# A change to a kernel

A Trainium2 kernel in Tile. Each change is traced through the code before it is run; then its result is given, and at the end why.

## The inputs

From the reference program:

~~~python
D_MODEL = 1024
BATCH = 1
SEQ = 512
DEPTH = 2
HEAD_DIM = 64
NSA_HEADS = 8
NSA_KV_GROUPS = 1
NSA_HPG = NSA_HEADS // NSA_KV_GROUPS
SB_HEADS = 4
SB_HEAD_DIM = 128
ROPE_THETA = 500000.0
ROT_DIM = HEAD_DIM // 4
CMP_BLOCK = 32
CMP_STRIDE = 16
CMP_HIDDEN = 256
SEL_BLOCK = 64
SEL_TOP_N = 8
WINDOW = 512
Q_BLOCK = 128
D_FF = 4 * D_MODEL
RMS_EPS = 1e-6
NSA_W = NSA_HEADS * HEAD_DIM
KV_W = NSA_KV_GROUPS * HEAD_DIM
SB_W = SB_HEADS * SB_HEAD_DIM
IN_W = NSA_W + 6 * KV_W + 3 * NSA_HEADS + 3 * SB_W + 2 * D_MODEL
GRID_W = 64
CTX_LEN = 256
N_MIXERS = 2
D_FF_2 = 4 * D_MODEL
N_MOD = 6
NORM_EPS = 1e-6
MLA_HEADS = 8
MLA_NOPE = 128
MLA_ROPE = 64
MLA_V = 128
MLA_Q_RANK = 384
MLA_KV_RANK = 256
ROPE_BASE = 10000.0
GLA_HEADS = 4
GLA_DK = D_MODEL // 2 // GLA_HEADS
GLA_DV = D_MODEL // GLA_HEADS
GLA_GATE_RANK = 16
GLA_TAU = 16.0
GLA_CHUNK = 64
_drawn_inputs = setup_inputs
def setup_inputs(seed=0):
    out = dict(first_inputs(seed))
    for name, value in second_inputs(seed + 1).items():
        if name != "x":
            out[name + "_2"] = value
    return out
def setup_inputs(seed=0):
    import zlib
    import numpy as np
    out = dict(_drawn_inputs(seed))
    spreads = {}
    factors = {'ctx_2': 2.671,
     'norm_g_2': 5.792,
     'mla_g_q_2': 8.0,
     'mla_g_kv_2': 8.0,
     'gla_b_gate_2': 6.349,
     'gla_g_o_2': 8.0}
    for name, (base, spread) in spreads.items():
        noise = np.random.default_rng([zlib.crc32(name.encode()), seed]).standard_normal(out[name].shape)
        drawn = base * np.exp(spread * noise) if base else spread * noise
        out[name] = jnp.asarray(drawn.astype(out[name].dtype))
    for name, factor in factors.items():
        out[name] = (out[name] * factor).astype(out[name].dtype)
    return out
~~~

## The kernel

This version passes the check below. Parts that the changes do not touch are left out, as marked.

~~~python
import math
from contextlib import ExitStack
from fractions import Fraction
import numpy as np
import concourse.bass as bass
import concourse.tile as tile
from concourse import mybir
from concourse.masks import make_identity
F32 = mybir.dt.float32
F32R = mybir.dt.float32r
I32 = mybir.dt.int32
AF = mybir.ActivationFunctionType
# ... lines 13 to 15 left out
P = 128
# ... lines 17 to 23 left out
SQK = 12
# ... lines 25 to 32 left out
class Stream:
    def __init__(self, n):
        self.n = n
        self.sl = [slice(a, a + 256) for a in range(0, n, 256)]
        self.all = slice(0, n)
        self.x = self.y = self.ht = self.r = self.acc = None
        self.chain = {}
class Builder:
# ... lines 41 to 51 left out
        self.wp = pool("wp", 2)
# ... lines 53 to 56 left out
        self.mm = pool("mm", 2, space=PSUM)
        self.sp = pool("sp", 4, space=PSUM)
        self.tp = pool("tp", 2, space=PSUM)
    def t(self, pool, shape, dt=F32, tag=None, bufs=None):
        self.n += 1
        kw = {}
        if tag is not None:
            kw["tag"] = tag
        if bufs is not None:
            kw["bufs"] = bufs
        return pool.tile(shape, dt, name=f"{tag or 'c'}_{self.n}", **kw)
    def ps(self, shape=(P, 512), dt=F32, pool=None, tag="mm"):
# ... lines 69 to 91 left out
        S.chain[sl.start] = gen
# ... lines 93 to 99 left out
    def ready(self, S, sl, ahead=True):
# ... lines 101 to 112 left out
    def act(self, out, in_, func, **kw):
# ... lines 114 to 118 left out
        elif func in (AF.Exp, AF.Ln) and self.table is not None:
# ... lines 120 to 128 left out
    def split(self, x, h, l):
        i = self.nc.scalar.copy(h, x).ins
        self.nc.vector.tensor_tensor(l, x, h.bitcast(F32), op=ALU.subtract)
        return i
    def wload(self, ap, both=False, pool=None, raws=(), after=()):
# ... lines 134 to 139 left out
        for a, b in ((0, hk), (hk, kt)):
            if a < b:
# ... lines 142 to 150 left out
                for x in range(a, b, step):
# ... lines 152 to 156 left out
                    e.tensor_tensor(l[:, x:z], raw[:, x - a:z - a], h[:, x:z].bitcast(F32), op=ALU.subtract)
        return h, l
    def wload_turned(self, ap, w):
# ... lines 160 to 163 left out
        h, lo = (o.rearrange("p k (b a e) -> p k b a e", a=2, b=2) for o in w)
        for b in range(2):
            nc.scalar.copy(h[:, :, b], x[:, :, :, b])
            nc.gpsimd.tensor_tensor(lo[:, :, b], x[:, :, :, b], h[:, :, b].bitcast(F32), op=ALU.subtract)
    def mac3(self, ps, wh, wl, mh, ml, first, last):
        nc = self.nc
        nc.tensor.matmul(ps, wh, mh, start=first, stop=False)
        nc.tensor.matmul(ps, wl, mh, start=False, stop=False)
        nc.tensor.matmul(ps, wh, ml, start=False, stop=last)
# ... lines 173 to 175 left out
    def feat_steps(self, out, ht, w, ms, sl, pool=None):
        ps = (self.ps(pool=self.sp, tag="s") if pool else self.ps())[:ms.stop - ms.start, :sl.stop - sl.start]
        out.append(ps)
        kt = len(ht)
        for k in range(kt):
            h, lo = ht[k]
            self.mac3(ps, w[0][:, k, ms], w[1][:, k, ms], h[:, sl], lo[:, sl], k == 0, k == kt - 1)
            yield
    def tok_steps(self, out, ht, w, n, i, pool=None):
        nc = self.nc
        ps = (self.ps(pool=self.sp, tag="s") if pool else self.ps())[:, :n]
        out.append(ps)
        sl = slice(i * P, (i + 1) * P)
        kt = len(ht)
        for k in range(kt):
            h, lo = ht[k]
            nc.tensor.matmul(ps, h[:, sl], w[0][:, k, :n], start=k == 0, stop=False)
            nc.tensor.matmul(ps, h[:, sl], w[1][:, k, :n], start=False, stop=False)
            nc.tensor.matmul(ps, lo[:, sl], w[0][:, k, :n], start=False, stop=k == kt - 1)
            yield
    def feat_major(self, *a):
        out = []
        for _ in self.feat_steps(out, *a):
            pass
        return out[0]
# ... lines 201 to 207 left out
        self.act(r, ps, AF.Ln, scale=1.0 / dim, bias=self.eps)
# ... lines 209 to 211 left out
    def inv_rms_cols(self, acc, dim, col, ps=None):
        nc = self.nc
        ps = (self.ps(pool=self.sp, tag="s") if ps is None else ps)[:, :2]
# ... lines 215 to 217 left out
        self.act(col, ps, AF.Ln, scale=1.0 / dim, bias=self.eps)
# ... lines 219 to 221 left out
    def total(self, acc, ps=None, first=True, last=True):
        if ps is None:
            ps = self.ps(pool=self.sp, tag="s")[:, :acc.shape[-1]]
        self.nc.tensor.matmul(ps, self.ones, acc, start=first, stop=last)
# ... lines 226 to 232 left out
    def add_sq(self, acc, x, first, s=None, eng=None):
        nc = self.nc
        if first:
            nc.scalar.activation(acc, x, AF.Square)
        else:
            if s is None:
                s = self.t(self.rp, [P, 256], F32, tag="sq", bufs=1)[:, :x.shape[-1]]
            nc.scalar.activation(s, x, AF.Square)
# ... lines 241 to 250 left out
    def new_parts(self, S):
        S.ht = [self.hpair(S.n) for _ in range(KT)]
    def scratch(self, S, k, sl):
        if S.y is not None:
            return S.y[:, k, sl]
        return self.t(self.tmp, [P, 512], F32, tag="t")[:, :256]
    def sum_sq(self, S, k, sl, ps):
        q = self.scratch(S, k, sl)
        self.nc.scalar.activation(q, S.x[:, k, sl], AF.Square)
        return self.total(q, ps, k == 0, k == KT - 1)
    def prep_plain(self, S, sl, gs, steps):
        nc = self.nc
        ps = None
        for k in steps:
            h, lo = (p[:, sl] for p in S.ht[k])
            x, g = S.x[:, k, sl], gs[:, k:k + 1]
            nc.scalar.activation(h, x, AF.Copy, scale=g)
            nc.vector.scalar_tensor_tensor(lo, x, g, h.bitcast(F32), op0=ALU.mult, op1=ALU.subtract)
# ... lines 269 to 271 left out
    def prep_mod(self, S, sl, gs, sh, steps):
        nc = self.nc
        ps = None
# ... lines 275 to 279 left out
        for k in range(KT):
            h, lo = (p[:, sl] for p in S.ht[k])
# ... lines 282 to 284 left out
            nc.vector.scalar_tensor_tensor(lo, t, sh[:, k:k + 1], h.bitcast(F32), op0=ALU.add, op1=ALU.subtract)
            yield
    def r_cols(self, r, sl, rc, first=0):
# ... lines 288 to 310 left out
        ps = self.ps(pool=self.tp, tag="tp")
# ... lines 312 to 317 left out
        ps = self.ps(pool=self.tp, tag="tp")
# ... lines 319 to 350 left out
        nc.gpsimd.memset(self.visb, 0.0)
        nc.gpsimd.affine_select(out=self.visb, in_=self.visb, pattern=[[P, 4], [-16, 32]], base=-31,
                                channel_multiplier=1, compare_op=ALU.is_ge, fill=-1e30)
        self.vis = self.t(c, [P, 4, 32], F32, tag="vis")
        nc.gpsimd.memset(self.vis, 1.0)
        nc.gpsimd.affine_select(out=self.vis, in_=self.vis, pattern=[[P, 4], [-16, 32]], base=-31,
                                channel_multiplier=1, compare_op=ALU.is_ge, fill=0.0)
        with self.tc.tile_pool(name="vec", bufs=1, reuse_waits="tile") as vp:
            self.rope_tables(vp)
            v2 = self.t(vp, [P, P], F32, tag="v2")
            nc.gpsimd.memset(v2, 0.0)
            row = 0
            self.vrow = {}
            for name, pat in (("ada_b_2", "l (k p) -> (l k) p"), ("mla_g_q_2", "l (k p) -> (l k) p"),
                              ("mla_g_kv_2", "l (k p) -> (l k) p"), ("gla_g_o_2", "l (k p) -> (l k) p"),
                              ("c_2", "l (k p) -> (l k) p"), ("c_ctx_2", "(k p) -> k p")):
                v = self.i[name].rearrange(pat, p=P)
                nc.sync.dma_start(v2[row:row + v.shape[0]], v)
                self.vrow[name] = row
                row += v.shape[0]
            self.g2 = self.t(c, [P, P], F32, tag="g2")
            ps = self.ps(pool=self.tp, tag="tp")
            nc.tensor.transpose(ps[:, :P], v2, self.ident)
            nc.scalar.copy(self.g2, ps[:, :P])
            self.sc = self.t(c, [P, 2, 8], F32, tag="sc")
            e = self.t(vp, [P, 16], F32, tag="silu")
            r0 = self.vrow["c_2"]
            cc = self.g2[:, r0:r0 + 16]
            nc.vector.tensor_scalar(e, cc, -1.0, 80.0, op0=ALU.mult, op1=ALU.min)
            self.act(e, e, AF.Exp)
            nc.vector.tensor_scalar(e, e, 1.0, None, op0=ALU.add)
            nc.vector.reciprocal(e, e)
            nc.vector.tensor_tensor(self.sc.rearrange("p a k -> p (a k)"), cc, e, op=ALU.mult)
    def vcol(self, name, k):
        c = self.vrow[name] + k
        return self.g2[:, c:c + 1]
    def rope_tables(self, vp):
        nc = self.nc
        ang = self.t(vp, [P, 4, 8], F32, tag="ang")
        for j, f in enumerate(ROPE_FREQ):
            nc.vector.tensor_scalar(ang[:, :, j], self.pos, f, None, op0=ALU.mult)
        x = self.t(vp, [P, 3, 4, 8], F32, tag="x3")
        n2 = self.t(vp, [P, 4, 8], F32, tag="n2")
        n1 = self.t(vp, [P, 4, 8], F32, tag="n1")
        tt = self.t(vp, [P, 4, 8], F32, tag="tt")
        big = 1.5 * 2.0 ** 23
        ts, stt = nc.vector.tensor_scalar, nc.vector.scalar_tensor_tensor
        ts(n2, ang, 2.0 ** -20, big, op0=ALU.mult, op1=ALU.add)
        ts(n2, n2, -big, None, op0=ALU.add)
        stt(tt, n2, -(2.0 ** 20), ang, op0=ALU.mult, op1=ALU.add)
        ts(n1, tt, 2.0 ** -10, big, op0=ALU.mult, op1=ALU.add)
        ts(n1, n1, -big, None, op0=ALU.add)
        stt(x[:, 0], n1, -(2.0 ** 10), tt, op0=ALU.mult, op1=ALU.add)
        (a20, b20), (a10, b10) = C20, C10
        ts(x[:, 1], n1, a10, None, op0=ALU.mult)
        ts(x[:, 2], n2, a20, None, op0=ALU.mult)
        xf = x.rearrange("p a b c -> p (a b c)")
        kk = self.t(vp, [P, 96], F32, tag="kk")
        def reduce(v, k):
            ts(k, v, 1.0 / (2 * math.pi), big, op0=ALU.mult, op1=ALU.add)
            ts(k, k, -big, None, op0=ALU.add)
            for piece in TWO_PI:
                stt(v, k, -piece, v, op0=ALU.mult, op1=ALU.add)
        reduce(xf, kk)
        s = self.t(vp, [P, 32], F32, tag="s32")
        nc.vector.tensor_tensor(s, xf[:, 0:32], xf[:, 32:64], op=ALU.add)
        nc.vector.tensor_tensor(s, s, xf[:, 64:96], op=ALU.add)
        stt(s, n1.rearrange("p a b -> p (a b)"), b10, s, op0=ALU.mult, op1=ALU.add)
        stt(s, n2.rearrange("p a b -> p (a b)"), b20, s, op0=ALU.mult, op1=ALU.add)
        reduce(s, kk[:, :32])
        c2 = self.t(vp, [P, 32], F32, tag="c32")
        ts(c2, s, math.pi / 2, -2 * math.pi, op0=ALU.is_gt, op1=ALU.mult)
        stt(c2, s, math.pi / 2, c2, op0=ALU.add, op1=ALU.add)
        lim = 3.1415925
        ts(s, s, lim, -lim, op0=ALU.min, op1=ALU.max)
        ts(c2, c2, lim, -lim, op0=ALU.min, op1=ALU.max)
        self.cos = self.t(self.const, [P, 4, 8], F32, tag="cos")
        self.sin = self.t(self.const, [P, 4, 8], F32, tag="sin")
        self.act(self.sin.rearrange("p a b -> p (a b)"), s, AF.Sin)
        self.act(self.cos.rearrange("p a b -> p (a b)"), c2, AF.Sin)
# ... lines 431 to 449 stand in the diff
            y = S.y[:, m, sl]
            if c == 0:
                nc.scalar.copy(y, ps)
            else:
                nc.vector.tensor_tensor(y, y, ps, op=ALU.add)
            if last:
                self.add_sq(S.acc[:, sl], y, m == 0, None, nc.gpsimd if sl.start and m < KT - 1 else nc.vector)
        w = []
        for u in range(2):
            w.append(self.wload(wv[:, 4 * c:4 * c + 4, u * 512:(u + 1) * 512]))
            if not last:
                for m in range(4):
                    for S, ht in zip(streams, parts):
                        put(S, 4 * u + m, S.all, self.feat_major(ht, w[u], slice(m * P, (m + 1) * P), S.all, m % 2))
                        self.tick()
        if last:
            for S, ht in zip(streams, parts):
                for sl in S.sl:
                    end = tail(S, sl) if tail and sl is S.sl[-1] else None
                    for m in range(KT):
                        ms = slice((m % 4) * P, (m % 4 + 1) * P)
                        put(S, m, sl, self.feat_major(ht, w[m // 4], ms, sl))
                        if m:
                            self.tick(LAST_TICKS[self.stage])
                        if end:
                            next(end)
                    if end:
                        self.settle()
                    self.chain(S, sl, end or finish(S, sl))
    def out_proj(self, w, streams, parts, finish):
        nc = self.nc
        self.stage += 1
        wv = w.rearrange("(k p) n -> p k n", p=P)
        part = dict(zip(streams, parts))
        def group(S, sl, w, m):
            ps = self.feat_major(part[S], w, slice((m % 2) * P, (m % 2 + 1) * P), sl)
            n = sl.stop - sl.start
            nc.scalar.copy(S.y[:, m, sl], ps)
            self.add_sq(S.acc[:, sl], ps, m == 0, self.t(self.tmp, [P, 512], F32, tag="t")[:, :n],
                        nc.gpsimd if m < 4 or sl.start and m < KT - 1 else nc.vector)
        unit = lambda u: self.wload(wv[:, :, u * 256:(u + 1) * 256])
        for u in range(2):
            w = unit(u)
            for m in range(2 * u, 2 * u + 2):
                for S in streams:
                    group(S, S.all, w, m)
        w = [unit(2), unit(3)]
        for S in streams:
            for sl in S.sl:
                for m in range(4, KT):
                    group(S, sl, w[m // 2 - 2], m)
                    if m > 4:
                        self.tick(OUT_TICKS[self.stage])
                self.chain(S, sl, finish(S, sl))
    def out_proj_rest(self, w, S, G, finish):
        nc = self.nc
        self.stage += 1
        wv = w.rearrange("(k p) n -> p k n", p=P)
        wb = self.wload(wv[:, :, 768:1024])
        wa = self.wload(wv[:, 6:8, 0:768])
        for i, sl in enumerate(S.sl):
            for n, m in enumerate((6, 7, 0, 1, 2, 3, 4, 5)):
                y = S.y[:, m, sl]
                if m < 6:
                    ps = self.feat_major(G.parts[6:8], wa, slice(m * P, (m + 1) * P), sl)
                    nc.vector.tensor_tensor(y, ps, G.y[m][i], op=ALU.add)
                else:
                    ps = self.feat_major(G.parts, wb, slice((m - 6) * P, (m - 5) * P), sl)
                    nc.scalar.copy(y, ps)
                self.add_sq(S.acc[:, sl], y, n == 0, self.t(self.tmp, [P, 512], F32, tag="t")[:, :256],
                            nc.gpsimd if n < 4 else nc.vector)
                if n or i:
                    self.tick(OUT_TICKS[self.stage])
            self.chain(S, sl, finish(S, sl))
    def mlp(self, w1, w2, streams, pool, finish, bg=None, tail=None):
        v1 = w1.rearrange("(k p) n -> p k n", p=P)
        v2 = w2.rearrange("(k p) n -> p k n", p=P)
        hid = {}
        def first(c):
            for S in streams:
                nb = 16 if len(streams) == 1 else 12
                hid[c, S] = [(self.t(pool, [P, S.n], F32R, tag=f"hid{S.n}", bufs=nb),
                              self.t(pool, [P, S.n], F32R, tag=f"hid{S.n}", bufs=nb)) for _ in range(4)]
            w = []
            for u in range(2):
                if bg is not None:
                    next(bg, None)
                    next(bg, None)
                w.append(self.wload(v1[:, :, c * 512 + u * 256:c * 512 + (u + 1) * 256], c == 0 and self.stage < 3))
                if c:
                    for m in range(2):
                        for S in streams:
                            part(w, c, S, S.all, 2 * u + m)
            if c == 0:
                for S in streams:
                    for sl in S.sl:
                        self.ready(S, sl)
                        for m in range(4):
# ... lines 548 to 556 stand in the diff
                first(c + 1)
            if bg is not None:
                for _ in range(BG):
                    next(bg, None)
            self.second(v2, c, c == 7, [hid.pop((c, S)) for S in streams], streams, finish, tail)
        if bg is not None:
            for _ in bg:
                pass
    def gn(self, blk, l, i):
        c = blk * 64 + (l * 4 + i) * 8
        return self.g1[:, c:c + 8]
    def load_x(self, S, pool):
        nc = self.nc
        xt = []
        for i in range(4):
            if i == 2:
                self.norm_vectors()
                self.first = self.first_w(0, 512)
            a = self.t(pool, [P, D], F32, tag="xt", bufs=4)
            nc.sync.dma_start(a, self.i["x"][0, i * P:(i + 1) * P, :])
            xt.append(a)
        def steps(sl):
            i0 = sl.start // P
            for k in range(0, KT, 2):
                ps = self.ps(pool=self.tp, tag="tp")
                for kk in range(2):
                    for i in range(2):
                        c = (2 * kk + i) * P
                        nc.tensor.transpose(ps[:, c:c + P], xt[i0 + i][:, (k + kk) * P:(k + kk + 1) * P], self.ident)
                e = nc.scalar.copy if k % 4 else nc.vector.tensor_copy
                e(S.x[:, k:k + 2, sl], ps.rearrange("p (k n) -> p k n", k=2))
                yield k
                yield k + 1
        return steps
    def rope(self, src, dst, i, nh, pool):
        nc = self.nc
        x = src[:, :, 0:16].rearrange("p h (b e) -> p h b e", b=2)
        o = dst[:, :, 0:16].rearrange("p h (b e) -> p h b e", b=2)
        cos = self.cos[:, i, :][:, None, :].to_broadcast([P, nh, 8])
        sin = self.sin[:, i, :][:, None, :].to_broadcast([P, nh, 8])
        a = self.t(pool, [P, nh, 2, 8], F32, tag="ropea")
        b = self.t(pool, [P, nh, 2, 8], F32, tag="ropeb")
        for q in range(2):
            nc.vector.tensor_tensor(a[:, :, q], x[:, :, q], cos, op=ALU.mult)
            nc.vector.tensor_tensor(b[:, :, q], x[:, :, 1 - q], sin, op=ALU.mult)
        nc.vector.tensor_tensor(o[:, :, 0], a[:, :, 0], b[:, :, 0], op=ALU.subtract)
        nc.vector.tensor_tensor(o[:, :, 1], a[:, :, 1], b[:, :, 1], op=ALU.add)
    def first_w(self, l, c):
        w_in = self.i["w_in"][l].rearrange("(k p) n -> p k n", p=P)
        return self.wload(w_in[:, :, c:c + 256], True)
    def nsa_keys(self, l, S, w_in, N, pool, kp, between):
        nc = self.nc
        w0 = self.first or self.first_w(l, 512)
        wq = None if self.first else self.first_w(l, 0)
        self.first = None
        N.kth = self.t(pool, [P, 2, 512], F32R, tag="kth", bufs=1)
        N.ktl = self.t(pool, [P, 2, 512], F32R, tag="ktl", bufs=1)
        N.vsp = self.t(pool, [P, 4, 2, 2, 64], F32R, tag="vsp", bufs=1)
        k2 = self.t(kp, [P, 512], F32, tag="k2", bufs=1)
        v2 = self.t(kp, [P, 512], F32, tag="v2", bufs=1)
        N.gates = self.t(pool, [P, 4, 24], F32, tag="gates", bufs=1)
        N.qf = [self.t(pool, [P, 512], F32, tag="qf", bufs=4) for _ in range(4)]
        rc8 = self.t(pool, [P, 4], F32, tag="rc8", bufs=1)
        rc = S.rc
        kvs = []
        N.next, N.raw = 2, [self.cmp_raw(l, N, n) for n in range(2)]
        def query(w, u, i):
            ps = self.tok_major(S.ht, w, 256, i, u == 0)
            N.last = [nc.scalar.activation(N.qf[i][:, u * 256:(u + 1) * 256], ps, AF.Copy, scale=rc8[:, i:i + 1]).ins]
        def turn_cmp(i):
            sl = slice(i * P, (i + 1) * P)
            pt = self.ps(pool=self.tp, tag="tp")
            nc.tensor.transpose(pt[:, :P], kvs[i][:, 0:P], self.ident)
            o = 1 if i == 0 else 0
            for q, dst in ((0, k2), (64, v2)):
                nc.scalar.copy(dst[0:64, sl], pt[q:q + 64, :P])
                nc.vector.tensor_copy(dst[64:128, i * P - 1 + o:(i + 1) * P - 1], pt[q:q + 64, o:P])
        def keys(i):
            kvf = kvs[i]
            kv4 = kvf[:, 128:384].rearrange("p (t x d) -> p t x d", t=2, x=2)
# ... lines 637 to 641 left out
            self.split(vv, N.vsp[:, i, :, 0], N.vsp[:, i, :, 1])
# ... lines 643 to 648 left out
        def turn_keys(i, kd):
# ... lines 650 to 653 left out
            self.split(pt[:, :256].rearrange("p (t q) -> p t q", t=2), N.kth[:, :, sl], N.ktl[:, :, sl])
        nc.vector.memset(k2[64:128, 511:512], 0.0)
        nc.vector.memset(v2[64:128, 511:512], 0.0)
        for sl in S.sl:
            self.ready(S, sl, l > 0)
            tiles = range(sl.start // P, sl.stop // P)
            for i in tiles:
                nc.vector.tensor_scalar(rc8[:, i:i + 1], rc[:, i:i + 1], 0.125, None, op0=ALU.mult)
                kvs.append(self.t(self.tmp, [P, 512], F32, tag="t"))
                ps = self.tok_major(S.ht, w0, 256, i)
# ... lines 664 to 685 left out
        for i in range(4):
            ps = self.tok_major(S.ht, w1, 152, i, True)
# ... lines 688 to 713 left out
        at = self.turn_blocks(uk, kp)
        ps = self.ps()
# ... lines 716 to 719 left out
        self.split(ps[:, :32], N.kch, N.kcl)
        at = self.turn_blocks(uv, kp)
        at4 = self.t(kp, [P, 2, 4, 32], F32, tag="at4", bufs=1)
        nc.vector.tensor_copy(at4, at[:, :, None, :].to_broadcast([P, 2, 4, 32]))
        ps = self.ps()
# ... lines 725 to 727 left out
        self.split(ps[:, :64], vc[:, 0], vc[:, 1])
# ... lines 729 to 755 left out
    def compress(self, l, kv, src, pet, pool, N):
# ... lines 757 to 764 left out
        self.split(a, st[:, :, 0], st[:, :, 1])
        ps = self.ps(pool=self.sp, tag="s")
# ... lines 767 to 789 left out
        at = self.t(pool, [P, 2, 32], F32, tag="cat", bufs=2)
# ... lines 791 to 795 left out
        tiles = {}
# ... lines 797 to 826 left out
    def q_turned(self, qf, pool, tag):
# ... lines 828 to 830 left out
        self.split(qv, hl[:, :, 0], hl[:, :, 1])
# ... lines 832 to 853 left out
    def nsa_cmp(self, i, N, T, pool):
        nc = self.nc
        ps = self.ps(pool=self.sp, tag="s")
# ... lines 857 to 864 left out
        nc.vector.tensor_tensor(sc, sc, st[:, 0][:, :, None].to_broadcast([P, 8, 32]), op=ALU.subtract)
# ... lines 866 to 878 left out
        self.split(pt[:, :256].rearrange("p (g q) -> p g q", g=2), T.pch, T.pcl)
# ... lines 880 to 912 left out
    def nsa_out(self, i, pr, pp, N, T, outs, pool):
# ... lines 914 to 920 left out
        def turn(j):
# ... lines 922 to 928 left out
            self.split(pt.rearrange("p (t q) -> p t q", t=2), th, tl)
# ... lines 930 to 946 left out
        sl = slice(i * P, (i + 1) * P)
        self.split(o, outs[pr][0][:, sl], outs[pr][1][:, sl])
    def stick_breaking(self, l, S, w_in, extra, before_out, pool):
# ... lines 950 to 954 left out
        def project(u):
            for q, (base, sc) in enumerate(((920, P ** -0.5), (920 + 512, 1.0))):
                w = self.wload(w_in[:, :, base + u * 256:base + (u + 1) * 256])
                for x in range(2):
                    out = []
                    yield from self.feat_steps(out, S.ht, w, slice(x * P, (x + 1) * P), S.all)
# ... lines 961 to 963 left out
                    lo = self.t(pool, [P, 512], F32R, tag="sqk", bufs=SQK)
                    self.split(f, h, lo)
                    parts[q, 2 * u + x] = (h, lo)
        def values():
            for u in range(2):
                w = self.wload(w_in[:, :, c0 + u * 256:c0 + (u + 1) * 256])
                for i in range(4):
                    out = []
                    yield from self.tok_steps(out, S.ht, w, 256, i, u and i % 2)
# ... lines 973 to 975 left out
                    self.split(f, svh[i][:, sl], svl[i][:, sl])
# ... lines 977 to 990 left out
    def sb_weights(self, heads, pool):
        nc = self.nc
        zs, sph, spl, at = {}, {}, {}, {}
        for h, q, k in heads:
            for j in (3, 2, 1, 0):
# ... lines 996 to 1008 left out
                self.split(e, sph[h, j], spl[h, j])
                zs[h, j] = z
                self.fill(2)
        for h, _, _ in heads:
            for j in (3, 2, 1, 0):
# ... lines 1014 to 1025 left out
                self.split(a, ah, al)
# ... lines 1027 to 1029 left out
    def sb_out(self, at, heads, svh, svl, pool):
        outs = []
        for h in heads:
# ... lines 1033 to 1037 left out
            self.ahead = [self.split(po, *outs[-1])]
        return outs
    def merge_steps(self, S, w_in, td):
        nc = self.nc
        for u in range(8):
            c0 = 2456 + u * 256
            w = self.wload(w_in[:, :, c0:c0 + 256])
            for m in range(2):
                out = []
                yield from self.feat_steps(out, S.ht, w, slice(m * P, (m + 1) * P), S.all)
# ... lines 1048 to 1050 left out
    def hybrid(self, l, S, xd):
# ... lines 1052 to 1080 left out
        with tc.tile_pool(name=f"mid{l}", bufs=1, reuse_waits="tile") as mp:
# ... lines 1082 to 1085 left out
            with tc.tile_pool(name=f"sb{l}", bufs=2, reuse_waits="tile") as pool:
# ... lines 1087 to 1089 left out
                for u, w in enumerate(ws):
                    for m in range(4):
# ... lines 1092 to 1094 left out
                        ps = self.feat_major(pb, w, slice(m * P, (m + 1) * P), S.all, m % 2)
# ... lines 1096 to 1104 left out
                        h, lo = self.hpair()
                        nc.scalar.activation(h, a, AF.Copy, scale=0.5)
                        nc.vector.scalar_tensor_tensor(lo, a, 0.5, h.bitcast(F32), op0=ALU.mult, op1=ALU.subtract)
                        mt.append((h, lo))
                self.reload()
        return mt
    def block1(self):
# ... lines 1112 to 1126 left out
        for sl in L.sl:
            self.chain(L, sl, to_hybrid(0, sl, steps(sl)))
        for l in range(2):
            mt = self.hybrid(l, L, xd[l])
            if l == 1:
                C = Stream(CTX)
# ... lines 1133 to 1136 left out
            with tc.tile_pool(name=f"ffh{l}", bufs=1, reuse_waits="tile") as pool:
# ... lines 1138 to 1141 left out
                def mid_step(S, sl):
                    S.ht = mt
# ... lines 1144 to 1164 left out
    def ada(self, l, pool):
# ... lines 1166 to 1172 left out
        def total(u, acc):
            for s, a in enumerate(acc):
                h = self.t(self.tmp, [P, 512], F32R, tag="t")
                lo = self.t(self.tmp, [P, 512], F32R, tag="t")
                self.split(a, h, lo)
                ps = self.ps(pool=self.tp, tag="tp")
                nc.tensor.matmul(ps[0:1], self.onesr[:, 0:1], h, start=True, stop=False)
                nc.tensor.matmul(ps[0:1], self.onesr[:, 0:1], lo, start=False, stop=True)
# ... lines 1181 to 1270 left out
    def mla(self, L, C):
        nc, tc = self.nc, self.tc
        od = self.dram.tile([8, P, CTX + SEQ], F32, name="mla_o")
        M = type("M", (), {})()
# ... lines 1275 to 1277 left out
        with ExitStack() as last:
# ... lines 1279 to 1299 left out
            def low_rank(S, sl, w, name, k, n):
                for x in range(n):
                    ps = self.feat_major(S.ht, w, slice(x * P, (x + 1) * P), sl, x % 2)
# ... lines 1303 to 1307 left out
            def split_low(S, sl, name, gname, parts, n):
                for k in range(n):
                    c = raw[name, S][:, k, sl]
                    g = self.vcol(gname, k)
                    h, lo = (p[:, sl] for p in parts[S][k])
                    nc.scalar.activation(h, c, AF.Copy, scale=g)
                    nc.vector.scalar_tensor_tensor(lo, c, g, h.bitcast(F32), op0=ALU.mult, op1=ALU.subtract)
                    yield
            def low_rank_r(S, sl, name, dim, r, col, f):
                a = acc[name, S][:, sl]
                o = sl.start // P + (0 if S is C else 2)
# ... lines 1319 to 1322 left out
                if r is not None:
# ... lines 1324 to 1329 left out
            def rotary_key(S, sl, w):
                ps = self.feat_major(S.ht, w, slice(0, 64), sl)
                kr = self.t(rpool, [P, 256], F32, tag="krt", bufs=1)
                if S is C:
# ... lines 1334 to 1339 left out
                self.split(kr, M.kr[S][0][:, sl], M.kr[S][1][:, sl])
# ... lines 1341 to 1369 left out
    def mla_heads(self, M, L, C, od, enter):
# ... lines 1371 to 1395 left out
        def key(x, S, k):
# ... lines 1397 to 1401 left out
            self.split(f, *k[x, S])
# ... lines 1403 to 1408 left out
        def project(hp, pool):
# ... lines 1410 to 1412 left out
            def query(x, S):
# ... lines 1414 to 1416 left out
                self.split(out[0], *q[x, S])
            def rope(S):
# ... lines 1419 to 1421 left out
                if S is L:
# ... lines 1423 to 1425 left out
                for r, o in zip((slice(0, 64), slice(64, 128)), qr[S]):
                    nc.scalar.copy(o[r], src[r])
                    t = slice(64 - r.start, 128 - r.start)
                    nc.vector.tensor_tensor(o[t], src[r], o[r].bitcast(F32), op=ALU.subtract)
            def value(i):
# ... lines 1431 to 1435 left out
                for k in range(2):
                    h, lo = M.kv[S][k]
                    nc.tensor.matmul(p3, h[:, sl], wv[0][:, k], start=k == 0, stop=False)
                    nc.tensor.matmul(p3, h[:, sl], wv[1][:, k], start=False, stop=False)
                    nc.tensor.matmul(p3, lo[:, sl], wv[0][:, k], start=False, stop=k == 1)
                f = self.t(self.tmp, [P, 512], F32, tag="t")[:, :256]
                nc.scalar.activation(f, ps, AF.Copy, scale=M.kc[:, i:i + 1])
                self.split(f, vh[:, i].rearrange("p h d -> p (h d)"), vl[:, i].rearrange("p h d -> p (h d)"))
# ... lines 1444 to 1505 left out
    def mla_soft(self, S, sl, q, k, qr, x, M, L, C, pool):
        nc = self.nc
        keys = ((C, 0), (L, 1)) if S is L else ((C, 0),)
# ... lines 1509 to 1511 left out
        for i in range(2):
            c = sl.start // P + i
            qs = slice(c * P, (c + 1) * P)
            col = M.qc[:, (0 if S is C else 2) + c:(0 if S is C else 2) + c + 1]
# ... lines 1516 to 1527 left out
            if S is L:
# ... lines 1529 to 1534 left out
            if S is L:
# ... lines 1536 to 1540 left out
    def mla_out(self, h, S, sl, pb, head, L, C, od, pool, parts):
# ... lines 1542 to 1544 left out
        nk = (CTX + (SEQ if S is L else 0)) // P
        po = self.ps()[:, :256]
        def turn(j):
# ... lines 1548 to 1553 left out
            self.split(pt, th, tl)
# ... lines 1555 to 1566 left out
        if parts is not None:
            self.split(po, *(p[:, sl] for p in parts))
# ... lines 1569 to 1571 left out
        off = sl.start + (CTX if S is L else 0)
        nc.sync.dma_start(od[h, :, off:off + 256], o)
    def mixed_parts(self, od, n, off, ks=range(KT)):
        out = []
        for k in ks:
            t = self.t(self.tmp, [P, 512], F32, tag="t")[:, :n]
            self.nc.sync.dma_start(t, od[k, :, off:off + n])
            h, lo = self.hpair(n)
            self.split(t, h, lo)
            out.append((h, lo))
# ... lines 1582 to 1587 left out
    def gla_first(self, L, C):
# ... lines 1589 to 1597 left out
        nc.gpsimd.tensor_tensor(w1[1][:, :, :, 0:16], raw, w1[0][:, :, :, 0:16].bitcast(F32), op=ALU.subtract)
# ... lines 1599 to 1603 left out
    def gla(self, L, C, pool, late):
# ... lines 1605 to 1611 left out
        def low_rank(S, sl):
            z = G.z[S][:, sl]
            ps = self.feat_major(S.ht, w1, slice(0, 64), sl)
            for a in range(2):
                r, r2 = slice(32 * a, 32 * a + 16), slice(64 + 32 * a, 64 + 32 * a + 16)
                nc.scalar.copy(z[r], ps[r])
                nc.vector.tensor_tensor(z[r2], ps[r], z[r].bitcast(F32), op=ALU.subtract)
        def head(hd, dense):
# ... lines 1620 to 1623 left out
            def key(S, sl):
                out = []
                yield from self.feat_steps(out, S.ht, wkq, slice(0, P), sl)
                off = 0 if S is C else CTX
                nc.scalar.copy(J.kt[:, off + sl.start:off + sl.stop], out[0])
            def query(sl):
                out = []
                yield from self.feat_steps(out, L.ht, wkq, slice(P, 2 * P), sl)
                nc.scalar.activation(J.qt[:, sl], out[0], AF.Copy, scale=P ** -0.5)
            def value(i):
                S, c = (C, i) if i < 2 else (L, i - 2)
                out = []
                yield from self.tok_steps(out, S.ht, wv, 256, c)
                self.split(out[0], *J.v[i])
            if dense:
                wkq, wv = first_qk, first_v
                for S, sl in runs:
# ... lines 1641 to 1643 left out
                    if S is L:
                        yield from query(sl)
                    o = sl.start // P + (0 if S is C else 2)
# ... lines 1647 to 1660 left out
            for c in (3, 2, 1, 0):
                out = []
                yield from self.tok_steps(out, L.ht, wr, 256, c)
# ... lines 1664 to 1700 left out
        nc.gpsimd.tensor_tensor(G.w2[1], w2r, G.w2[0].bitcast(F32), op=ALU.subtract)
# ... lines 1702 to 1717 left out
    def gla_head(self, hd, J, G, L, C, yd, pool):
# ... lines 1719 to 1723 left out
        def state(a, k, i, S):
# ... lines 1725 to 1728 left out
            if S is None:
# ... lines 1730 to 1734 left out
        def scaled(a, i, S):
            h = self.t(pool, [P, 256], F32R, tag="gsh", bufs=2)
            lo = self.t(pool, [P, 256], F32R, tag="gsl", bufs=2)
            col = ec[i][:, a, 0:1]
            nc.scalar.activation(h, S, AF.Copy, scale=col)
            nc.vector.scalar_tensor_tensor(lo, S, col, h.bitcast(F32), op0=ALU.mult, op1=ALU.subtract)
            return h, lo
        def gates(i, hd=hd):
# ... lines 1743 to 1754 left out
            nc.vector.scalar_tensor_tensor(e, pg, 0.0, e, op0=ALU.min, op1=ALU.subtract)
            gh = self.t(pool, [P, 2, P], F32R, tag="ggh", bufs=2)
            gl = self.t(pool, [P, 2, P], F32R, tag="ggl", bufs=2)
            self.split(e.rearrange("p (a n) -> p a n", a=2), gh, gl)
# ... lines 1759 to 1782 left out
        def turn(i):
# ... lines 1784 to 1787 left out
            if i >= 2:
                xs[i] = pair("gx", 2, (P, 2, P))
                self.split(x, *xs[i])
                qf[i], qb[i] = pair("gqf", 4), pair("gqb", 3)
                self.split(y[:, 0], *qf[i])
                self.split(y[:, 1], *qb[i])
            if i != 2:
                kb[i] = pair("gkb", 2)
                self.split(pt[:, P:2 * P], *kb[i])
            if i != 5:
                kf[i] = pair("gkf", 4)
                self.split(pt[:, 0:P], *kf[i])
        def inside(i):
# ... lines 1801 to 1814 left out
            self.split(m, *a)
# ... lines 1816 to 1823 left out
        S = Sf = None
# ... lines 1825 to 1846 left out
        S = Sf
        ys = {}
        def close(i):
# ... lines 1850 to 1856 left out
            nc.scalar.activation(y, o, AF.Square, accum_out=w)
# ... lines 1858 to 1862 left out
        def put(i):
            c = i - 2
            pt = self.ps(pool=self.tp, tag="tp")
            for x in range(2):
# ... lines 1867 to 1869 left out
                if hd == 3 and c % 2:
                    sl = slice((c - 1) * P, (c + 1) * P)
                    self.split(yt[x][:, sl], *(p[:, sl] for p in G.parts[6 + x]))
# ... lines 1873 to 1890 left out
    def block2(self, L, C, xld):
# ... lines 1892 to 1894 left out
        for l in range(2):
            streams = [L, C] if l == 0 else [L]
            self.leaving = ExitStack()
            xp = self.leaving.enter_context(tc.tile_pool(name=f"ffmx{l}", bufs=1, side="right", reuse_waits="tile"))
            with tc.tile_pool(name=f"ffmh{l}", bufs=1, reuse_waits="tile") as pool:
                for S, xd in zip(streams, (xld if l == 0 else xl1, self.xcd)):
# ... lines 1901 to 1904 left out
                def mid_step(S, sl):
                    m = self.mod[l, 0 if S is L else 1]
                    S.ht = parts[0 if S is L else 1]
                    return self.prep_mod(S, sl, m[:, 4], m[:, 3], self.residual(S, sl, m[:, 2]))
                def end_step(S, sl, l=l):
                    s = 0 if S is L else 1
                    steps = self.residual(S, sl, self.mod[l, s][:, 5])
                    if l == 0:
                        m = self.mod[1, s]
                        yield from self.prep_mod(S, sl, m[:, 1], m[:, 0], steps)
                        if S is L:
# ... lines 1916 to 1918 left out
                if l == 0:
                    self.out_proj(self.i["mla_w_o_2"][0], streams, parts, mid_step)
# ... lines 1921 to 1923 left out
                self.mlp(self.i["mlp_w1_2"][l], self.i["mlp_w2_2"][l], streams, pool, end_step, tail=tail)
# ... lines 1925 to 2046 left out
~~~

## The check

Each version is built for the chip and then run in the instruction-level simulator with its race detector on. The run must end, and the outputs must be finite and agree with the reference within bounds. A version can fail by a data race, a semaphore race, a deadlock, NaN or inf, wrong values, a read of memory that it has not written, or a refusal by the build. The simulator fills memory that was never written with NaN and refuses most reads of bytes that still belong to an earlier tile. Tile gives a tile its slot at its first write; tiles of one tag take their slots in the order in which the code first writes them, while other ready work may be reordered; a deadlock over slots is found when the kernel is built.

## Change 1, to the kernel above

~~~diff
--- before.py
+++ after.py
@@ -431,19 +431,16 @@
         self.reload()
         self.dump("cos", self.cos)
         self.dump("sin", self.sin)
-    def square_parts(self, ps, r, h, lo, quick):
+    def square_parts(self, ps, r, h, lo):
         nc = self.nc
         a = self.t(self.tmp, [P, 512], F32, tag="t")[:, :ps.shape[-1]]
         if r is not None:
             nc.vector.scalar_tensor_tensor(a, ps, 0.0, r, op0=ALU.max, op1=ALU.mult)
+            nc.scalar.activation(ps, a, AF.Square)
         else:
             nc.scalar.activation(a, ps, AF.Relu)
-        nc.scalar.activation(h, a, AF.Square)
-        if quick:
-            nc.scalar.activation(a, a, AF.Square)
-        else:
-            nc.vector.tensor_tensor(a, a, a, op=ALU.mult)
-        nc.vector.tensor_tensor(lo, a, h.bitcast(F32), op=ALU.subtract)
+            nc.vector.scalar_tensor_tensor(ps, ps, 0.0, a, op0=ALU.max, op1=ALU.mult)
+        self.split(ps, h, lo)
     def second(self, wv, c, last, parts, streams, finish, tail):
         nc = self.nc
         def put(S, m, sl, ps):
@@ -548,9 +545,9 @@
                             part(w, c, S, sl, m)
                             self.tick(FIRST_TICKS[self.stage])
         def part(w, c, S, sl, m):
-            ps = self.feat_major(S.ht, w[m // 2], slice((m % 2) * P, (m % 2 + 1) * P), sl, c == 0 and m % 2)
+            ps = self.feat_major(S.ht, w[m // 2], slice((m % 2) * P, (m % 2 + 1) * P), sl, m % 2)
             h, lo = hid[c, S][m]
-            self.square_parts(ps, None if S.r is None else S.r[:, sl], h[:, sl], lo[:, sl], c == 0)
+            self.square_parts(ps, None if S.r is None else S.r[:, sl], h[:, sl], lo[:, sl])
         first(0)
         for c in range(8):
             if c < 7:
~~~

### Trace

1. The diff by hunk.
 - Hunk 1 rewrites `square_parts` and drops the parameter `quick`. In the `r` branch, `nc.scalar.activation(ps, a, AF.Square)` now writes the square back into the PSUM tile. In the other branch, `nc.vector.scalar_tensor_tensor(ps, ps, 0.0, a, op0=ALU.max, op1=ALU.mult)` writes PSUM in place. Both end in `self.split(ps, h, lo)`. Buffers: one `tmp` tile of tag `"t"`, the PSUM bank behind `ps`, and the `hid` pair.
 - Hunk 2 changes the last argument of `feat_major` from `c == 0 and m % 2` to `m % 2`, so odd `m` uses pool `sp`, tag `"s"`, for all eight `c`. It also drops `c == 0` from the call.

2. Signature. The new `def square_parts(self, ps, r, h, lo)` takes four arguments. The call passes `ps`, `None if S.r is None else S.r[:, sl]`, `h[:, sl]`, `lo[:, sl]`, which is four. No other call stands in the printed lines, and no use of `quick` is left in the body. The names agree.

3. Arithmetic of the `r` branch. Let p be the matmul sum. The first instruction gives a = max(p, 0)·r. ScalarE then writes a² over `ps`. `split` runs `self.nc.scalar.copy(h, x)`, so h is a² rounded to F32R, and then l = a² − h by `nc.vector.tensor_tensor(l, x, h.bitcast(F32), op=ALU.subtract)`. The old code formed h by Square straight into F32R and lo from an fp32 a². Both give h + lo ≈ a² to the same accuracy. With p = −2 both give 0; with p = 3 and r = 0.5 both give 2.25.

4. Arithmetic of the other branch. a = Relu(p) goes to SBUF while `ps` still holds p. The next instruction computes max(p, 0)·a = Relu(p)². For p = −2, a is 0 and max(p, 0) is 0, so the product is 0. For p = 3 it is 9. Does the in-place write disturb its own input? Input and output are the same access pattern, element for element, so each element is read at the address it is later written to. The warning about partial overlap in the Trainium skill's page "VectorE: DVE Perf Modes" concerns shifted operands and the two-port mode. That mode needs SBUF operands and a single source; here a PSUM operand and a second tensor rule it out.

5. Operand legality, one instruction at a time.
 - `nc.scalar.activation(ps, a, AF.Square)`: ScalarE, SBUF to PSUM. `ps` comes from `ps(self, shape=(P, 512), dt=F32, ...)`, so the element is 4 bytes, which "PSUM — Partial Sum Buffer" requires of a ScalarE or VectorE write.
 - `scalar_tensor_tensor(ps, ps, 0.0, a, ...)`: the same page allows at most one PSUM tensor input for VectorE. The inputs are `ps` in PSUM, an immediate, and `a` from `self.tmp`, whose pool carries no visible PSUM argument and whose tiles elsewhere serve as matmul operands and DMA targets. One PSUM input only.
 - `split(ps, h, lo)`: ScalarE reads PSUM into F32R; VectorE reads `ps` in PSUM and `h` in SBUF. Again one PSUM input. GpSimd touches none of it.

6. Shapes. `feat_steps` slices `[:ms.stop - ms.start, :sl.stop - sl.start]`, hence 128 by 512 for `S.all` of a 512-column stream, and 128 by 256 for a slice or for a context stream. `a` is cut to `ps.shape[-1]`. `h[:, sl]` and `lo[:, sl]` have the same width. 512 fp32 values are 2 KiB, one bank.

7. Can ScalarE and VectorE meet in the bank at once? In the `r` branch the order is VectorE reads `ps` and writes `a`; ScalarE reads `a` (a true dependency) and writes `ps`; ScalarE copies `ps` to `h`; VectorE reads `ps` and `h`. The two ScalarE instructions share a queue, and Tile tracks the read after write through `ps` and adds what waiting is needed. The final subtraction cannot begin before `h` exists. In the other branch ScalarE reads `ps` to make `a`, VectorE needs `a`, the copy needs VectorE's write, and the subtraction needs `h`. Each step on the bank is chained by data to the one before it, so no pair overlaps.

8. Does the engine write upset a later accumulation? The written-bits are not changed by ScalarE or VectorE. The next `feat_major` tile in that bank starts through `mac3` with `start=first`, true at `k == 0`, which overwrites. No matmul adds to `ps` after the square is stored, since the group closes with `stop=last` at `k == kt - 1`. The read by `split` is of bytes that the square has just written across the full slice.

9. Slots of `sp`. There are 2 + 4 + 2 = 8 banks and the diff changes no `bufs`. For c = 0, m = 0, 1, 2, 3 take mm, sp, mm, sp in both versions. For c = 1 the first trip has u = 0, m = 0 and 1: `part(w, c, S, S.all, 2 * u + m)` gives mm then sp, where before it was mm twice. A middle trip at c = 4 and the last at c = 7 do the same, two sp tiles per stream and c.

10. Could those extra `sp` tiles wait on each other? A chained generator can hold an `"s"` tile over its yields: `sum_sq` accumulates `ps` from `k == 0` to `KT - 1`. A new tile is stuck only if four earlier ones are held by accesses that the code issues later. In `first(c)` with c > 0 no `tick` stands between a `feat_major` and its `square_parts`, so one extra tile is open at a time and its last reader, the subtraction in `split`, is traced at once. The c = 0 loop takes `sp` for odd m with `self.tick(FIRST_TICKS[self.stage])` between parts, and `second`, before the last c, passes `m % 2` as its pool with `self.tick()` after each `put`. The depth at the new places is therefore one tile beyond whatever generators hold, no deeper than those places reach while their generators are part-way. `next(bg, None)` precedes the load, and the printed piece of `ada` uses `self.tp`. The rest of `ada` and of `prep_mod` is left out.

11. The slots of `mm`. With odd parts gone to `sp`, `mm` sees fewer tiles. Each `ps` now lives through the split rather than being freed after the first read, which costs time only: the releasing instructions need `a`, `h` and `lo`, and the `hid` pair. Could the `hid` slots close a cycle? With one stream, `nb` is 16 and each c takes 8 tiles. `first(c + 1)` is traced before `second(c)`, so 16 are live at most, both sets fitting. With two streams `nb` is 12 for each tag `hid{S.n}`: c = 1 takes 4 new ones free and 4 that need c = 0's tiles.

12. That last count needs closing. At c = 1, tiles 13 to 16 of the tag are first written only once tiles 1 to 4 of c = 0 are read by `second(v2, 0, ...)`, traced later. So `ps` of parts 2 and 3 now stays held until `hid` frees. In the old code `a` held the value and `ps` was freed early; now the bank is kept. For c = 1 the order is m = 0, 1 (u = 0), then m = 2, 3 (u = 1), each for L and C. Tiles 9 to 12 cover m = 0 and 1; parts 2 and 3 wait. The held `ps` are L and C of m = 2 in `mm` (2 of 2) and L and C of m = 3 in `sp` (2 of 4).

13. Does `second(c = 0)` need those banks? It asks `put(S, 4 * u + m, ..., self.feat_major(ht, w[u], ..., m % 2))`, with m = 0 on `mm`. Slots of one tag go in code order, so that `mm` tile comes after the two held by part 2 of c = 1. Those are released by `split`, whose copy writes `h`, tile 13 of its tag. Tile 13 needs tile 1, the `h` of m = 0 at c = 0, released only after its last read in `second(c = 0)`. That read is in the matmuls of every `put` there, up to u = 1, m = 3, and each even `put` needs an `mm` bank. The cycle is: the `mm` bank waits for `split`, `split` waits for `hid`, `hid` waits for `second`, `second` waits for the `mm` bank.

14. Check against the old code. There the first reader of `ps` wrote `a`, so `ps` was freed without any `hid` tile; four `a` tiles then waited in `tmp`, and the banks turned over. The change removes that escape. The condition is two streams, which block 2 gives: `streams = [L, C] if l == 0 else [L]`, with `self.mlp(..., streams, ...)`. The tags differ, `hid512` and `hid256`, and each has 12 slots against 16 tiles.

15. Weighing. Values, operand rules and bank ordering all close. The wait over slots in steps 12 and 13 depends only on printed counts: 12 slots, 8 tiles for each c and stream, 2 `mm` banks. It holds on every schedule, since one tag's slots are given in code order, and it is met when the kernel is built. The forecast is a deadlock in block 2's first MLP.

Verdict before the run: it deadlocks (chance of passing: 7 in 100).

### Result

The version deadlocked.

~~~text
DeadlockException: Deadlock detected!
Tile hid512_3885_21553 (needed by I-21733, InstTensorCopy from kernel.py::130) is waiting for a slot of tag 'hid512' of pool 'ffmh0' (bufs=12); all of that tag's slots are held by hid512_3825_21038, hid512_3826_21039, hid512_3827_21040, hid512_3828_21041, hid512_3829_21042, hid512_3830_21043, hid512_3831_21044, hid512_3832_21045, hid512_3881_21549, hid512_3882_21550, hid512_3883_21551, hid512_3884_21552.
Tile hid256_3893_21561 (needed by I-21763, InstTensorCopy from kernel.py::130) is waiting for a slot of tag 'hid256' of pool 'ffmh0' (bufs=12); all of that tag's slots are held by hid256_3833_21046, hid256_3834_21047, hid256_3835_21048, hid256_3836_21049, hid256_3837_21050, hid256_3838_21051, hid256_3839_21052, hid256_3840_21053, hid256_3889_21557, hid256_3890_21558, hid256_3891_21559, hid256_3892_21560.
Tile mm_3925_21835 (needed by I-21836, InstMatmult from kernel.py::170) is waiting for a slot of tag 'mm' of pool 'mm' (bufs=2); all of that tag's slots are held by mm_3913_21705, mm_3915_21735.
Tile wh_3961_22085 (needed by I-22089, InstTensorCopy from kernel.py::153) is waiting for a slot of tag 'wh' of pool 'wp' (bufs=2); all of that tag's slots are held by wh_3921_21825, wh_3933_21947.
Tile wraw_3976_22221 (needed by I-22222, InstDMACopy from kernel.py::148) is waiting for a slot of tag 'wraw' of pool 'wp' (bufs=3); all of that tag's slots are held by wraw_3963_22087, wraw_3964_22091, wraw_3975_22217.
If the tiles on a line above must be live at the same time, raise bufs= for their tag or give some of them another tag.
  line 2040, in kernel: with tile.TileContext(nc) as tc, ExitStack() as ctx:
~~~

## Trying a fix

Steps 12 and 13 found it: I-21733 and I-21763 are copies waiting for hid512_3885 and hid256_3893; mm_3913 and mm_3915 stay held, and mm_3925 waits. The repair here releases PSUM before those copies. Only the branch without r needs it; 16 slots would cost SBUF.

~~~diff
--- before.py
+++ after.py
@@ -440,5 +440,6 @@
         else:
             nc.scalar.activation(a, ps, AF.Relu)
-            nc.vector.scalar_tensor_tensor(ps, ps, 0.0, a, op0=ALU.max, op1=ALU.mult)
+            nc.vector.scalar_tensor_tensor(a, ps, 0.0, a, op0=ALU.max, op1=ALU.mult)
+            ps = a
         self.split(ps, h, lo)
     def second(self, wv, c, last, parts, streams, finish, tail):
~~~

The last PSUM access now needs only `a`, so both mm banks turn over before the hid tiles are free. The four waiting `a` tiles match the original code. The in-place product is element for element. The `r` branch keeps its PSUM square: block 2's shift in `prep_mod` makes a later `r` factor implausible there, and the message shows no block 1 wait. The remaining risks are that inference and the extra sp tiles. Chance of passing: 88 in 100.

The patched version passed the check.

The pass confirms that freeing `ps` before the `hid` copies breaks the cycle; it does not test the `r` branch with two streams, and the patched version was not run on a chip. The patch cures the fault. It gives up the in-place PSUM write of the branch without `r`, also for one stream, where 16 slots suffice. That block 2 takes this branch was inferred before the run, since the lines that set `S.r` are left out. The pass bears it out: the patch changes nothing in the `r` branch, so a two-stream MLP on that branch would still have deadlocked. The `r` branch would need the same mend if it met two streams.

## Why change 1 failed

The rule of order comes from the setting: a tag's slots go out in the order in which the code first writes its tiles; and here a bank is free only after its last reader. Before the change the only reader of `ps` in `square_parts` wrote `a`, in both branches, so `ps` was freed without a `hid` slot. With two streams, only that early release let `second` for c = 0 run while parts of c = 1 waited for `hid`.

On a chip. The build stops while the instructions are being ordered, so no program exists and nothing reaches a chip.

The trace in hindsight. The forecast was right. Steps 12 and 13 decided it, and their counts match the holders that the message lists.

Step 10 is false in "one extra tile is open at a time": the splits of part 3 wait too, so two `sp` tiles, L's and C's, stay held, as step 12 then counts. Its test, that a tile is stuck only if earlier ones are held by "accesses that the code issues later", is too narrow as well: the `split` copies that wait are traced before the matmul that needs the next `mm` tile.

Step 11 is false in "which costs time only": with 12 slots the longer hold closes the cycle, as step 13 shows.

Step 14's account of the earlier code, "four `a` tiles then waited in `tmp`", rests on a pool depth that is left out; the pass of the patched version, where `a` again outlives `ps`, supports it. That version still takes `sp` for odd `m` at every `c`, so step 10's doubt about held `"s"` tiles did not come true once `ps` was freed early.

To carry over. When a change makes a tile's last access wait, directly or through another instruction, for a slot of another tag, count that other tag's slots against the tiles live at once for each stream count, and see whether the code that frees them needs a slot of the held tile's own tag.
